# A change to a kernel

A Trainium2 kernel in raw Bass. Each change is traced through the code before it is run; then its result is given, and at the end why.

## The inputs

From the reference program:

~~~python
D_MODEL = 1024
BATCH = 1
SEQ = 1024
DEPTH = 2
GLA_HEADS = 4
GLA_DK = 32
GLA_DV = 64
GLA_RANK = 16
GLA_GATE_TEMP = 16.0
DIFF_HEADS = 4
DIFF_HD = 64
DIFF_DV = 2 * DIFF_HD
HGRN_HEADS = 4
HGRN_DK = 64
HGRN_DV = 64
CHUNK = 16
Q_BLOCK = 128
ROPE_THETA = 10000.0
EPS = 1e-6
F_FLOOR = 1e-30
GLA_W = GLA_HEADS * GLA_DV
DIFF_W = DIFF_HEADS * DIFF_DV
HGRN_W = HGRN_HEADS * HGRN_DV
MIX_W = GLA_W + DIFF_W + HGRN_W
IN_SIZES = (
    GLA_HEADS * GLA_DK, GLA_HEADS * GLA_DK, GLA_W, GLA_W, GLA_RANK, GLA_RANK,
    DIFF_HEADS * 2 * DIFF_HD, DIFF_HEADS * 2 * DIFF_HD, DIFF_W, DIFF_W,
    HGRN_HEADS * HGRN_DK, HGRN_HEADS * HGRN_DK, HGRN_HEADS * HGRN_DK, HGRN_W, HGRN_W,
)
IN_W = sum(IN_SIZES)
DEPTH_2 = 1
GRID_W = 64
CTX_LEN = 256
NA_HEADS = 8
NA_HEAD_DIM = 64
NA_WIDTH = NA_HEADS * NA_HEAD_DIM
NA_KH = 8
NA_KW = 16
DN_HEADS = 8
DN_DK = 64
DN_DV = 64
DN_QK_W = DN_HEADS * DN_DK
DN_WIDTH = DN_HEADS * DN_DV
DN_CONV_W = 2 * DN_QK_W + DN_WIDTH
DN_CHUNK = 64
def setup_inputs(seed=0):
    out = dict(first_inputs(seed))
    for name, value in second_inputs(seed + 1).items():
        if name != "x":
            out[name + "_2"] = value
    return out
def setup_inputs(seed=0):
    import zlib
    import numpy as np
    out = dict(_drawn_inputs(seed))
    spreads = {}
    factors = {'gla_ba_fwd': 2.727,
     'gla_ba_bwd': 2.929,
     'ctx_2': 8.0,
     'c_ctx_2': 4.718,
     'mod_b_2': 8.0,
     'norm_w_2': 8.0,
     'na_q_norm_2': 8.0,
     'na_k_norm_2': 8.0,
     'na_rpb_2': 8.0,
     'dn_A_log_2': 5.317,
     'dn_norm_w_2': 8.0,
     'w_o_na_2': 3.209}
    for name, (base, spread) in spreads.items():
        noise = np.random.default_rng([zlib.crc32(name.encode()), seed]).standard_normal(out[name].shape)
        drawn = base * np.exp(spread * noise) if base else spread * noise
        out[name] = jnp.asarray(drawn.astype(out[name].dtype))
    for name, factor in factors.items():
        out[name] = (out[name] * factor).astype(out[name].dtype)
    return out
~~~

## The kernel

This version passes the check below. Parts that the changes do not touch are left out, as marked.

~~~python
from contextlib import ExitStack
import math
import numpy as np
import concourse.bass as bass
from concourse import mybir
F32 = mybir.dt.float32
U32 = mybir.dt.uint32
F32R = mybir.dt.float32r
HIGH = 0xFFFFF000
ALU = mybir.AluOpType
ACT = mybir.ActivationFunctionType
AX = mybir.AxisListType.X
P = 128
D = 1024
T = 1024
NT = T // P
# ... lines 17 to 31 left out
def bc(ap, shape):
    return ap.broadcast_to(shape)
# ... lines 34 to 37 left out
        self.sem, self.base, self.total, self.step, self.name = sem, base, total, step, name
        self.given = 0
    def inc(self):
        self.given += 1
        return self.sem, self.step
# ... lines 43 to 45 left out
class Order:
    def __init__(self, engine, sem):
        self.engine, self.sem, self.n = engine, sem, 0
    def mark(self, instruction):
        instruction.then_inc(self.sem, 1)
        self.n += 1
        return self.sem, self.n
    def chain(self, instruction):
        self.engine.wait_ge(*self.mark(instruction))
class Kit:
    def __init__(self, nc, args, out, ctx):
# ... lines 57 to 60 left out
        self.vo = Order(nc.vector, nc.alloc_semaphore("dve_order"))
        self.so = Order(nc.scalar, nc.alloc_semaphore("act_order"))
        self.go = Order(nc.gpsimd, nc.alloc_semaphore("pool_order"))
        self.psum = ctx.enter_context(nc.psum_tensor("psum", [P, 8, 512], F32))
# ... lines 65 to 67 left out
    def at(self, name, shape, offset, dtype=F32):
# ... lines 69 to 71 left out
        return self.nc.dram_tensor(name, shape, F32, kind="Internal").ap()
class Stage:
    def __init__(self, k, name, bottom=None):
        self.k, self.nc, self.a, self.ps, self.ident, self.name = k, k.nc, k.a, k.psum, k.ident, name
        self.top = k.bottom if bottom is None else bottom
        self.borrowed = []
    def tile(self, name, shape, dtype=F32):
# ... lines 79 to 83 left out
    def event(self, kind, name, total):
        free, k = self.k.free[kind], self.k
        sem = free.pop(0) if free else k.nc.alloc_semaphore(f"{kind}_{len(k.spent)}")
        step = 16 if kind == "dma" else 1
# ... lines 88 to 125 left out
        for _ in by_time(*(paced(program(), start, step) for program, (_, start, step) in zip(programs, parts))):
            pass
    for s, _, _ in parts:
# ... lines 129 to 143 left out
        SP = self.nc.sync
# ... lines 145 to 151 left out
class Norm(Stage):
    def __init__(self, k, name, bottom, src, n, out, first, weight, shift=None):
        super().__init__(k, name, bottom)
        self.src, self.n, self.out, self.first, self.weight, self.shift = src, n, out, first, weight, shift
# ... lines 156 to 158 left out
        self.consts = self.event("dma", "consts", 1 if shift is None else 2)
# ... lines 160 to 164 left out
        SP = self.nc.sync
# ... lines 166 to 173 left out
    def act(self):
        S, high = self.nc.scalar, self.out[0]
        def split(t):
            S.wait_ge(*self.cutoff(t))
            cols = slice((self.first + t) * P, (self.first + t + 1) * P)
            S.activation(high[:, :, cols], self.cut[:, t % 2], ACT.Copy).then_inc(*self.high.inc())
        for t in range(self.n):
# ... lines 181 to 187 left out
            S.activation(self.rs[:, s:s + 1], self.rs[:, s:s + 1], ACT.Exp, scale=-0.5).then_inc(*self.rstd.inc())
# ... lines 189 to 192 left out
    def dve(self):
        V, low = self.nc.vector, self.out[1]
        V.wait_ge(*self.consts(self.consts.total - 1))
        def split(t):
# ... lines 197 to 201 left out
            V.tensor_scalar(self.cut[:, s].bitcast(U32), h_ps.bitcast(U32), HIGH, None, ALU.bitwise_and).then_inc(*self.cutoff.inc())
            V.wait_ge(*self.cutoff(t))
            cols = slice((self.first + t) * P, (self.first + t + 1) * P)
            V.tensor_tensor(low[:, :, cols], h_ps, self.cut[:, s], ALU.subtract).then_inc(*self.low.inc())
# ... lines 206 to 222 left out
        PE = self.nc.tensor
# ... lines 224 to 232 left out
class Project(Stage):
    def __init__(self, k, name, bottom, h_t, groups, w, width, dst, col0=0, row_of=lambda t: t * P, act_share=1):
        super().__init__(k, name, bottom)
        self.h_t, self.groups, self.w, self.width, self.dst, self.col0, self.row_of = h_t, groups, w, width, dst, col0, row_of
# ... lines 237 to 239 left out
        self.first = [sum(len(g) for g in groups[:c]) for c in range(len(groups) + 1)]
# ... lines 241 to 251 left out
    def sp(self):
        SP = self.nc.sync
        for c in range(len(self.groups)):
# ... lines 255 to 257 left out
            first = self.col0 + c * self.width
# ... lines 259 to 264 left out
        PE = self.nc.tensor
# ... lines 266 to 281 left out
    def dve_split(self):
        V = self.nc.vector
        for c in range(len(self.groups)):
# ... lines 285 to 289 left out
            V.tensor_scalar(self.cut[:].bitcast(U32), self.raw[:].bitcast(U32), HIGH, None, ALU.bitwise_and).then_inc(*self.cutoff.inc())
            yield self.start(c) + 2.7
            V.wait_ge(*self.cutoff(c))
            if c >= 2:
                V.wait_ge(*self.product(self.first[c - 1] - 1))
            V.tensor_tensor(self.wl[:, c % 2], self.raw[:], self.cut[:], ALU.subtract).then_inc(*self.low.inc())
    def dve_copies(self):
        V = self.nc.vector
        for j in range(self.items):
# ... lines 299 to 304 left out
            V.tensor_copy(self.y[:, j % 4, :], self.ps[:, j % 4, 0:self.width]).then_inc(*self.copied[1].inc())
# ... lines 306 to 309 left out
    def act_split(self):
        S = self.nc.scalar
        for c in range(len(self.groups)):
            yield self.start(c) + 2.6
            S.wait_ge(*self.cutoff(c))
            if c >= 2:
                S.wait_ge(*self.product(self.first[c - 1] - 1))
            S.activation(self.wh[:, c % 2], self.cut[:], ACT.Copy).then_inc(*self.high.inc())
    def act_copies(self):
        S = self.nc.scalar
        for j in range(self.items):
# ... lines 321 to 326 left out
            S.activation(self.y[:, j % 4, :], self.ps[:, j % 4, 0:self.width], ACT.Copy).then_inc(*self.copied[0].inc())
    def act_keeps(self):
        S = self.nc.scalar
        for j, (c, t) in enumerate(self.work):
            yield j + 1.3
            S.wait_ge(*self.copy_of(j))
            row, first = self.row_of(t), self.col0 + c * self.width
# ... lines 334 to 369 stand in the diff
            SP.dma_start(self.ba[:, 0:1], a["gla_ba_fwd"][layer:layer + 1, :].rearrange("a p -> p a")).then_inc(*c.inc())
            SP.dma_start(self.ba[:, 1:2], a["gla_ba_bwd"][layer:layer + 1, :].rearrange("a p -> p a")).then_inc(*c.inc())
            SP.dma_start(self.lbt[:, 3:4], bc(a["c_layers"][layer:layer + 1, 0:1], [P, 1])).then_inc(*c.inc())
            SP.dma_start(self.lbl[:].rearrange("p l t -> p (l t)"), a["hgrn_lb_logits"].rearrange("l (t p) -> p (l t)", p=P)).then_inc(*c.inc())
        for n in range(NT):
            nat, loaded = self.nats[:, n % 2], self.nat[n % 2]
            rows = self.p1[n * P:(n + 1) * P]
            if n >= 2:
                SP.wait_ge(*self.attended(n - 2))
            SP.dma_start(nat[:, 0:512], rows[:, 0:512]).then_inc(*loaded.inc())
            SP.dma_start(nat[:, 512:544], rows[:, GA:GA + 32]).then_inc(*loaded.inc())
            SP.dma_start(nat[:, 544:1568], rows[:, HQ:HQ + 1024]).then_inc(*loaded.inc())
            yield
    def woven(self, prepare, attend):
        for _ in prepare(0):
            yield
# ... lines 386 to 392 stand in the diff
        PE.wait_ge(*self.nat[n % 2](3 * (n // 2) + 2))
        if n:
            PE.wait_ge(*self.fed(n - 1))
        for j in range(2):
            last = PE.transpose(ps[0:16, 6, j * P:j * P + P], nat[:, 512 + 16 * j:528 + 16 * j], ident[:])
        last.then_inc(*self.at_turned.inc())
        for j in range(4):
            last = PE.transpose(ps[:, 7, j * P:j * P + P], nat[:, 800 + j * P:928 + j * P], ident[:])
        last.then_inc(*self.gates.inc())
        PE.wait_ge(*self.at_copied(n))
# ... lines 403 to 407 left out
        for j, col in enumerate((0, 544, 672, 128)):
            last = PE.transpose(ps[:, 6, j * P:j * P + P], nat[:, col:col + P], ident[:])
        last.then_inc(*self.qk_turned.inc())
        for _ in range(6):
# ... lines 412 to 417 left out
        for _ in range(2):
            yield
        PE.wait_ge(*self.kn_copied(n))
        for r in range(2):
            for j, (col, w, at) in enumerate(self.VCOL):
                last = PE.matmul(ps[:, 6 + r, at:at + w], self.kn[:, r, j * P:(j + 1) * P], nat[:, col:col + w], start=True, stop=True)
        last.then_inc(*self.updated.inc())
        yield
# ... lines 426 to 463 stand in the diff
        V.wait_ge(*self.floored(0))
        c(V.tensor_tensor(lb[:], lbl[:, 0, :], lbl[:, 1, :], ALU.add))
        c(V.reciprocal(lb[:], lb[:]))
        c(V.tensor_tensor(lb[:], lb[:], lbl[:, 1, :], ALU.mult))
# ... lines 468 to 471 left out
    def two(x):
        return x.rearrange("p (j t) -> p j t", j=2)
    @staticmethod
    def by_channels(x, j):
        return x.rearrange("p (r j t) -> p j r t", r=2, j=2)[:, j]
# ... lines 477 to 483 stand in the diff
        V.tensor_scalar(lt[:, 1, :], ps[:, 6, 384:512], self.ba[:, 1:2], None, ALU.add).then_inc(*self.biased.inc())
        yield
        V.wait_ge(*self.log_z(n))
        V.scalar_tensor_tensor(out=e[:, 0, :], in0=ps[:, 7, :], scalar=0.0, in1=z[:], op0=ALU.min, op1=ALU.subtract)
        V.scalar_tensor_tensor(out=e[:, 1, :], in0=ps[:, 7, :], scalar=0.0, in1=z[:], op0=ALU.max, op1=ALU.add).then_inc(*self.signs.inc())
        yield
        V.wait_ge(*self.log_a(n))
        c(V.scalar_tensor_tensor(out=lt[:], in0=lt[:], scalar=0.0, in1=two(f1[:, 0:256]), op0=ALU.min, op1=ALU.subtract))
        V.tensor_scalar(lg[:, :, 0, :], lt[:], 1.0 / 16.0, None, ALU.mult)
        yield
        V.wait_ge(*self.sig_f(n))
# ... lines 495 to 498 left out
        V.tensor_scalar(f1[:], f1[:], 2.0 ** -50, None, ALU.max).then_inc(*self.clamped.inc())
        V.wait_ge(*self.sig_k(n))
# ... lines 501 to 503 left out
        V.wait_ge(*self.log_f(n))
        for r, half in enumerate((slice(0, 256), slice(256, 512))):
            m = vo.mark(V.tensor_tensor(lg[:, r, 1:3, :], two(f1[:, half]), two(f2[:, half]), ALU.add))
        V.wait_ge(*m)
        if n:
            V.wait_ge(*self.spaced(LEVELS * n - 1))
            V.wait_ge(*self.edges(n - 1))
        for j in range(3):
            V.tensor_tensor_scan(out=b[:, 0, j, :], data0=self.one[:], data1=lg[:, 0, j, :], initial=0.0, op0=ALU.mult, op1=ALU.add)
            last = V.tensor_tensor_scan(out=b[:, 1, j, ::-1], data0=self.one[:], data1=lg[:, 1, j, ::-1], initial=0.0, op0=ALU.mult, op1=ALU.add)
        last.then_inc(*self.summed.inc())
        yield
        V.wait_ge(*self.summed(n))
        if n:
            V.wait_ge(*self.keys(n - 1))
        V.tensor_tensor(kd[:, 0], bc(b[:, 0, :, P - 1:P], [P, 3, P]), b[:, 0], ALU.subtract)
# ... lines 520 to 582 stand in the diff
        yield
        S.wait_ge(*self.gates(n))
        c(S.activation(z[:], ps[:, 7, :], ACT.Abs))
        c(S.activation(z[:], z[:], ACT.Exp, scale=-1.0))
        S.activation(z[:], z[:], ACT.Ln, bias=1.0).then_inc(*self.log_z.inc())
        S.wait_ge(*self.biased(n))
        c(S.activation(f1[:, 0:256], self.lt[:].rearrange("p j t -> p (j t)"), ACT.Abs))
        c(S.activation(f1[:, 0:256], f1[:, 0:256], ACT.Exp, scale=-1.0))
        S.activation(f1[:, 0:256], f1[:, 0:256], ACT.Ln, bias=1.0).then_inc(*self.log_a.inc())
# ... lines 592 to 599 stand in the diff
        S.activation(sg[:, 0, :], e[:, 0, :], ACT.Exp).then_inc(*self.sig_f.inc())
        S.activation(sg[:, 1, :], e[:, 1, :], ACT.Exp, scale=-1.0).then_inc(*self.sig_k.inc())
        yield
        yield
        S.wait_ge(*self.clamped(n))
        S.activation(f1[:], f1[:], ACT.Ln)
        S.activation(f2[:], f2[:], ACT.Ln, scale=2.0 ** 50).then_inc(*self.log_f.inc())
# ... lines 607 to 612 left out
        S.activation(kd[:], kd[:], ACT.Exp).then_inc(*self.edges.inc())
        yield
        for l in range(1, LEVELS + 1):
            if l == 3:
                S.wait_ge(*self.keys(n))
                S.activation(self.kn[:], ps[:, 6:8, 0:384], ACT.Copy).then_inc(*self.kn_copied.inc())
            S.wait_ge(*self.spaced(LEVELS * n + l - 1))
# ... lines 620 to 652 stand in the diff
    def __init__(self, k, layer, qd, u, gt, o, o_scan, bottom):
        super().__init__(k, f"states{layer}", bottom)
        self.qd, self.u, self.gt, self.o, self.o_scan = qd, u, gt, o, o_scan
        self.s = self.tile("s", [P, NT, 2, 512])
        self.state = self.event("dve", "state", 2 * (NT - 1))
        self.read, self.added = self.event("pe", "read", NT), self.event("dve", "added", NT)
        self.stored = self.event("dma", "stored", NT)
    def at(self, r, c):
        return 2 * ((c if r == 0 else NT - 1 - c) - 1) + r
    def dve(self):
        V, s, u, gt = self.nc.vector, self.s, self.u, self.gt
        for n in range(1, NT):
            for r, cur, prev in ((0, n, n - 1), (1, NT - 1 - n, NT - n)):
# ... lines 666 to 668 left out
                V.wait_ge(*self.state(self.at(r, prev)))
# ... lines 670 to 678 left out
    def pe(self):
        PE = self.nc.tensor
        for c in range(NT):
            rs = [r for r in range(2) if c != (0, NT - 1)[r]]
            for r in rs:
                PE.wait_ge(*self.state(self.at(r, c)))
# ... lines 685 to 692 left out
        SP = self.nc.sync
# ... lines 694 to 698 left out
class DiffPrepare(Stage):
# ... lines 700 to 702 left out
        t, sig = self.tile, self.event
# ... lines 704 to 706 left out
        self.cosines, self.first, self.turned, self.copied_v = (sig("dve", x, NT) for x in ("cosines", "first", "turned", "copied_v"))
# ... lines 708 to 716 left out
        SP = self.nc.sync
# ... lines 718 to 725 left out
    def dve(self):
        V = self.nc.vector
# ... lines 728 to 733 left out
        for n in range(NT):
# ... lines 735 to 743 left out
            V.tensor_tensor(yv[:, :, 0], yv[:, :, 0], tmp, ALU.subtract).then_inc(*self.first.inc())
# ... lines 745 to 750 left out
    def pool(self):
        G = self.nc.gpsimd
        for n in range(NT):
# ... lines 754 to 759 left out
            G.wait_ge(*self.first(n))
            G.tensor_tensor(tmp, xv[:, :, 0], sin, ALU.mult).then_inc(*self.sines2.inc())
    def pe(self):
        PE = self.nc.tensor
# ... lines 764 to 773 left out
    def act(self):
        S = self.nc.scalar
        for n in range(NT):
# ... lines 777 to 781 left out
            S.activation(self.tr[:, s, 0:512], self.ps[:, 2 * s], ACT.Copy).then_inc(*self.copied_s.inc())
# ... lines 783 to 788 left out
class DiffAttention(Stage):
# ... lines 790 to 793 left out
        t, sig, n = self.tile, self.event, self.STEPS
        self.q, self.kk, self.v = t("q", [P, 2, T]), t("kk", [P, 2, T]), t("v", [P, 2, NT, P])
        self.lv, self.lm, self.lt = t("lv", [P, 4, 64]), t("lm", [P, 4]), t("lt", [P, 1])
        self.nm, self.sm, self.rs = t("nm", [P, 2, 2]), t("sm", [P, 2, 2]), t("rs", [P, 2, 2])
        self.w, self.wt, self.o = t("w", [P, 2, 2, T]), t("wt", [P, 2, T]), t("o", [P, 2, NT, P])
        self.consts = sig("dma", "consts", 5)
# ... lines 800 to 802 left out
        self.scored, self.peaked, self.exped = sig("pe", "scored", 2 * n), sig("dve", "peaked", 2 * n), sig("act", "exped", 2 * n)
        self.combined, self.turned = sig("dve", "combined", n), sig("pe", "turned", n)
        self.copied_s, self.copied_v = sig("act", "copied_s", n), sig("dve", "copied_v", n)
        self.valued, self.o_copied = sig("pe", "valued", n), sig("act", "o_copied", n)
    def sp(self):
        SP, a, L = self.nc.sync, self.a, self.layer
        for j, name in enumerate(("diff_lq1", "diff_lk1", "diff_lq2", "diff_lk2")):
            SP.dma_start(self.lv[:, j], bc(a[name][L:L + 1, :], [P, 64])).then_inc(*self.consts.inc())
        with self.nc.allow_non_contiguous_dma(reason="one value per partition"):
            SP.dma_start(self.lt[:], bc(a["c_layers"][L:L + 1, 1:2], [P, 1])).then_inc(*self.consts.inc())
# ... lines 813 to 820 left out
    def pe(self):
        PE, ps = self.nc.tensor, self.ps
        def scores(n):
# ... lines 824 to 829 left out
            for half in range(2):
                for cc in range(2):
# ... lines 832 to 834 left out
                    if half:
                        last.then_inc(*self.scored.inc())
        def values(n):
# ... lines 838 to 840 left out
            if n >= 2:
                PE.wait_ge(*self.o_copied(n - 2))
# ... lines 843 to 864 left out
        V, c = self.nc.vector, self.k.vo.chain
# ... lines 866 to 900 left out
        S = self.nc.scalar
# ... lines 902 to 936 left out
class Merge1(Stage):
# ... lines 938 to 941 left out
        t, sig = self.tile, self.event
# ... lines 943 to 946 left out
        self.weight, self.consts = sig("dma", "weight", 1), sig("dma", "consts", 14)
# ... lines 948 to 957 left out
        SP, a, L = self.nc.sync, self.a, slice(self.layer, self.layer + 1)
# ... lines 959 to 985 left out
        G = self.nc.gpsimd
# ... lines 987 to 993 left out
        V, c = self.nc.vector, self.k.vo.chain
        V.wait_ge(*self.consts(13))
        c(V.tensor_scalar(self.hw[:, 256:768], self.hw[:, 256:768], self.dsc[:], None, ALU.mult))
        for _ in self.dve_gate(0):
# ... lines 998 to 1005 left out
    def dve_gate(self, n):
        V, c, s, e, o, ss, rs = self.nc.vector, self.k.vo.chain, n % 2, self.e, self.o, self.ss, self.rs
        heads = lambda x, a, b, w: x[:, a:b].rearrange("p (h d) -> p h d", d=w)
# ... lines 1009 to 1017 left out
        V.scalar_tensor_tensor(out=e[:], in0=self.g[:, s], scalar=0.0, in1=e[:], op0=ALU.min, op1=ALU.subtract).then_inc(*self.logs.inc())
# ... lines 1019 to 1034 left out
        V, s = self.nc.vector, n % 2
# ... lines 1036 to 1041 left out
        V.scalar_tensor_tensor(out=self.y[:, s], in0=self.y_ps(n), scalar=self.ys[:, s:s + 1], in1=self.pw[:], op0=ALU.mult, op1=ALU.mult).then_inc(*self.y_scaled.inc())
# ... lines 1043 to 1045 left out
        S = self.nc.scalar
        S.dma_start(self.wo[:], self.a["w_out"][self.layer].rearrange("(k p) n -> p k n", p=P)).then_inc(*self.weight.inc())
        for _ in self.act_gate(0):
# ... lines 1049 to 1060 left out
        S, c, e, s = self.nc.scalar, self.k.so.chain, self.e, n % 2
# ... lines 1062 to 1075 left out
        S, s = self.nc.scalar, n % 2
# ... lines 1077 to 1084 left out
        S.activation(ys, ys, ACT.Exp, scale=-0.5).then_inc(*self.y_rstd.inc())
# ... lines 1086 to 1089 left out
        PE, ps = self.nc.tensor, self.ps
# ... lines 1091 to 1112 left out
        self.mod, self.p2, self.bank = mod, p2, bank
        t, sig = self.tile, self.event
        self.ct, self.e, self.m, self.b = t("ct", [P, KT, 2]), t("e", [P, KT, 2]), t("m", [2, 3 * D]), t("b", [2, 3 * D])
        self.nw, self.w, self.z = t("nw", [2, D]), t("w", [P, 2, KT, 512]), t("z", [P, 1536])
        self.consts, self.zeros, self.kept = sig("dma", "consts", 4), sig("dma", "zeros", 3), sig("dma", "kept", 1)
# ... lines 1118 to 1121 left out
        SP, a = self.nc.sync, self.a
# ... lines 1123 to 1137 left out
        V, c, m, e, ct = self.nc.vector, self.k.vo.chain, self.m, self.e, self.ct
# ... lines 1139 to 1156 left out
        S = self.nc.scalar
# ... lines 1158 to 1166 left out
        PE = self.nc.tensor
# ... lines 1168 to 1181 left out
        t, sig = self.tile, self.event
        self.z, self.r, self.t, self.cm = t("z", [120, 160]), t("r", [120, 31]), t("t", [64, 120, 64]), t("cm", [64, 64])
        self.consts, self.padded_out, self.skew, self.back, self.kept = (sig("dma", x, n) for x, n in (("consts", 2), ("padded_out", 1), ("skew", 64), ("back", 1), ("kept", 16)))
        self.padded, self.masked = sig("pool", "padded", 1), sig("pool", "masked", 1)
    def sp(self):
        SP = self.nc.sync
# ... lines 1188 to 1208 left out
        G = self.nc.gpsimd
# ... lines 1210 to 1215 left out
class NaPrepare(Stage):
    def __init__(self, k, p2, na_t, bottom, bank):
        super().__init__(k, "na_prep", bottom)
        self.p2, self.na_t, self.bank = p2, na_t, bank
        t, sig, n = self.tile, self.event, NT2
# ... lines 1221 to 1223 left out
        self.consts = sig("dma", "consts", 2)
# ... lines 1225 to 1228 left out
        SP = self.nc.sync
# ... lines 1230 to 1240 left out
        V, c = self.nc.vector, self.k.vo.chain
# ... lines 1242 to 1260 left out
        PE = self.nc.tensor
# ... lines 1262 to 1270 left out
    def act(self):
        S = self.nc.scalar
        for n in range(NT2):
            yield 3 * n + 0.5
            s, parts = n % 2, self.parts[n]
            nh, bank, stored = 8 * parts, self.bank + 2 * s, self.stored[s]
# ... lines 1277 to 1293 left out
class NaAttention(Stage):
# ... lines 1295 to 1299 left out
        t, sig, n = self.tile, self.event, self.STEPS
        self.q, self.kk, self.v = t("q", [P, 2, T]), t("kk", [P, 2, T2]), t("v", [P, 2, NT2, P])
        self.bt, self.b5, self.cr = t("bt", [P, 2, 2, 14, 64]), t("b5", [P, 2, 2, 10, 64]), t("cr", [P, 10])
        self.sc, self.nm, self.sm, self.rs = t("sc", [P, 2, 896]), t("nm", [P, 2]), t("sm", [P, 2]), t("rs", [P, 2])
# ... lines 1304 to 1309 left out
        self.scored, self.turned, self.valued = (sig("pe", x, n) for x in ("scored", "turned", "valued"))
        self.context, self.exped, self.copied_s = (sig("act", x, n) for x in ("context", "exped", "copied_s"))
        self.biased, self.peaked, self.copied_v, self.inverted, self.o_copied = (sig("dve", x, n) for x in ("biased", "peaked", "copied_v", "inverted", "o_copied"))
    def step(self, n):
# ... lines 1314 to 1317 left out
        SP, p2 = self.nc.sync, self.p2
# ... lines 1319 to 1333 left out
        G = self.nc.gpsimd
# ... lines 1335 to 1342 left out
    def pe(self):
        PE, ps = self.nc.tensor, self.ps
        def scores(n):
            pair, _, t, t0, nt, _ = self.step(n)
# ... lines 1347 to 1360 left out
        def values(n):
            pair, h, t, t0, nt, _ = self.step(n)
# ... lines 1363 to 1387 left out
    def dve(self):
        V, c, ps, sc = self.nc.vector, self.k.vo.chain, self.ps, self.sc
        grid = lambda x: x.rearrange("p (y x) -> p y x", x=64)
        def biases(n):
            pair, h, t, _, nt, e0 = self.step(n)
# ... lines 1393 to 1434 left out
    def act(self):
        S, ps, sc = self.nc.scalar, self.ps, self.sc
# ... lines 1437 to 1471 left out
        t, sig = self.tile, self.event
        self.al, self.dt, self.gb, self.s = t("al", [P, 16]), t("dt", [P, 16]), t("gb", [P, NT2, 32]), [t(f"s{i}", [P, NT2, 16]) for i in range(4)]
        self.consts, self.loaded, self.stored = sig("dma", "consts", 2), sig("dma", "loaded", 2), sig("dma", "stored", 3)
# ... lines 1475 to 1477 left out
        SP, a, tokens = self.nc.sync, self.a, lambda r, n: self.p2[r:r + n * P, BETA:BETA + 32].rearrange("(n p) c -> p n c", p=P)
# ... lines 1479 to 1529 left out
class DeltaPrepare(Stage):
# ... lines 1531 to 1578 left out
    def dve_unit(self, u):
# ... lines 1580 to 1597 left out
        if part < 2:
            q, heads = self.normed.index(u), lambda t: t.rearrange("p (h d) -> p h d", d=64)
# ... lines 1600 to 1648 left out
class Delta(Stage):
    N = T2 // 64
    SETS = 3
    HALVES = (slice(0, 64), slice(64, P))
    ROUNDS = 5
# ... lines 1654 to 1686 left out
    def heads(t):
# ... lines 1688 to 1695 left out
    def nat(t):
# ... lines 1697 to 1701 left out
    def side(t, i, s):
# ... lines 1703 to 1707 left out
    def sides(t, i, s):
        return t.rearrange("p (b n s u) -> p b n s u", b=2, s=2, u=2 << i)[:, :, :, s]
    def mask(self, l):
# ... lines 1711 to 1777 left out
    def pe_chunk(self, c):
        PE, ps, s, R, Z, H, nat, grp, side, packed = self.nc.tensor, self.ps, c % self.SETS, self.ROUNDS, self.SETS, self.HALVES, self.nat, self.grp, self.side, self.packed
# ... lines 1780 to 1782 left out
        col = lambda bank, first, j, width: (bank, slice(first + width * j, first + width * j + width))
        at = lambda o, place: ps[H[o], place[0], place[1]]
# ... lines 1785 to 1903 left out
    def dve_chunk(self, c):
        V, ps, s, R, Z, h3, heads, grouped, per, sides = self.nc.vector, self.ps, c % self.SETS, self.ROUNDS, self.SETS, self.h3, self.heads, self.grouped, self.per, self.sides
        B, A = self.banks(c), 2 * self.SETS
        k_ = self.x[s][:, 512:1024]
        beta, g, ct, lt, dec, xm, xt = self.gb[c][:, 0:8], self.gb[c][:, 8:16], self.ct[s], self.lt[s], self.dec[s], self.xm[s], self.xt[s]
# ... lines 1909 to 1936 left out
        for i in range(R):
# ... lines 1938 to 1946 left out
            left, right = sides(xm[:], i, 0), sides(xt[:], i, 1)
# ... lines 1948 to 1974 left out
    def act_chunk(self, c):
        S, ps, s, R, Z, N, grouped = self.nc.scalar, self.ps, c % self.SETS, self.ROUNDS, self.SETS, self.N, self.grouped
        B, A, H = self.banks(c), 2 * self.SETS, self.HALVES
# ... lines 1978 to 2007 left out
        S.activation(self.wt[s][:], ps[:, B:B + 2, 0:256], ACT.Copy).then_inc(*self.w_copied.inc())
        yield 17.5
        S.wait_ge(*self.u_made(c))
        S.activation(self.um[s][:], ps[:, B, :], ACT.Copy).then_inc(*self.u_copied.inc())
# ... lines 2012 to 2016 left out
class Merge2(Stage):
# ... lines 2018 to 2033 left out
    def two(self, bank):
        return self.ps[:, bank:bank + 2].rearrange("p a n -> p (a n)")
# ... lines 2036 to 2062 left out
    def act(self):
# ... lines 2064 to 2068 left out
        def gate(n):
# ... lines 2070 to 2081 left out
            S.activation(self.rs[:, s], self.rs[:, s], ACT.Exp, scale=-0.5).then_inc(*self.rstd.inc())
        def o_copy(n):
# ... lines 2084 to 2086 left out
            S.activation(self.bt[:, 0:512], self.ps[:, 0], ACT.Copy).then_inc(*self.bt_s.inc())
        gate(0)
        o_copy(0)
        for n in range(NT):
# ... lines 2091 to 2096 left out
            S.activation(self.yt[:, 0:512], self.ps[:, 6], ACT.Copy).then_inc(*self.yt_s.inc())
# ... lines 2098 to 2107 left out
    def dve(self):
        V, c = self.nc.vector, self.k.vo.chain
        V.wait_ge(*self.consts(1))
        def gate(n):
            s = n % 2
            V.wait_ge(*self.logged(n))
            V.scalar_tensor_tensor(out=self.e[:, s], in0=self.z[:, s], scalar=0.0, in1=self.e[:, s], op0=ALU.min, op1=ALU.subtract).then_inc(*self.logs.inc())
# ... lines 2115 to 2134 left out
        for n in range(NT):
# ... lines 2136 to 2142 left out
            V.tensor_tensor(y, self.two(2), e[:, D:2 * D], ALU.mult).then_inc(*self.na_gated.inc())
            V.wait_ge(*self.dn_made(n))
            V.tensor_tensor(e[:, 2 * D:3 * D], self.two(4), e[:, 2 * D:3 * D], ALU.mult).then_inc(*self.dn_gated.inc())
# ... lines 2146 to 2157 left out
            V.tensor_tensor(y, self.two(6), self.mg[:], ALU.mult).then_inc(*self.scaled.inc())
# ... lines 2159 to 2161 left out
    def pe(self):
# ... lines 2163 to 2168 left out
        def branch(b, n, made):
# ... lines 2170 to 2198 left out
def constants():
# ... lines 2200 to 2202 left out
    pos = np.arange(T, dtype=f)
    ang = pos[:, None] * (f(10000.0) ** (-np.arange(0, 64, 2, dtype=f) / f(64)))[None, :]
    out["c_rope1"] = np.concatenate([np.cos(ang), np.sin(ang)], 1).astype(f)
    fr = f(10000.0) ** (-np.arange(16, dtype=f) / f(16))
    t = np.arange(T)
    row, col = (t // 64).astype(f)[:, None] * fr, (t % 64).astype(f)[:, None] * fr
    out["c_rope2"] = np.stack([np.cos(row), np.cos(col), np.sin(row), np.sin(col)], 1).reshape(T, 64).astype(f)
    m = [np.eye(P)]
# ... lines 2211 to 2217 stand in the diff
        bd[64 * (h % 2):64 * (h % 2) + 64, 256 + 64 * h:256 + 64 * h + 64] = 1
    out["c_heads"] = bd
    out["c_layers"] = np.stack([np.array([0.0, 1.0]), np.array([0.8 - 0.6 * math.exp(-0.3 * l) for l in range(DEPTH)]),
                                np.array([1.0 - (0.8 - 0.6 * math.exp(-0.3 * l)) for l in range(DEPTH)])], 1).astype(f)
    r = np.arange(64)
    k, c = r[:, None], r[None, :]
    z = np.zeros((64, 64))
    both = lambda a, b: np.block([[a, z], [z, b]])
# ... lines 2226 to 2228 left out
    levels = [((k >> b) == (c >> b)) & ((k >> (b - 1)) != (c >> (b - 1))) for b in range(1, 7)]
# ... lines 2230 to 2298 left out
~~~

## The check

Each version is built for the chip and then run in the instruction-level simulator with its race detector on. The run must end, and the outputs must be finite and agree with the reference within bounds. A version can fail by a data race, a semaphore race, a deadlock, NaN or inf, wrong values, a read of memory that it has not written, or a refusal by the build. The simulator fills memory that was never written with NaN and refuses most reads of bytes that still belong to an earlier tile.

## Change 1, to the kernel above

~~~diff
--- before.py
+++ after.py
@@ -334,36 +334,38 @@
             S.dma_start(self.dst[row:row + P, first:first + self.width], self.y[:, j % 4, :]).then_inc(*self.kept[j % 4].inc())
 class Scan(Stage):
     VCOL = ((256, 256, 0), (1312, P, 256), (1440, P, 384))
-    GROUPS = ((0, 0, 0), (1, 0, 4), (0, 4, 0), (1, 2, 4), (1, 4, 0), (1, 6, 2))
+    GLA_LEVELS, HGRN_LEVELS = 6, 7
     def __init__(self, k, layer, p1, qd, u, gt, o, bottom):
         super().__init__(k, f"scan{layer}", bottom)
         self.layer, self.p1, self.qd, self.u, self.gt, self.o = layer, p1, qd, u, gt, o
         t = self.tile
-        self.nats, self.lmask, self.heads, self.wa, self.ba = t("nats", [P, 2, 1568]), t("lmask", [P, 8, P]), t("heads", [P, 512]), t("wa", [16, 2, P]), t("ba", [P, 2])
+        self.nats, self.mask32, self.mask64, self.heads, self.wa, self.ba = t("nats", [P, 2, 1568]), t("mask32", [P, 6, 32]), t("mask64", [P, 7, 64]), t("heads", [P, 512]), t("wa", [16, 2, P]), t("ba", [P, 2])
         self.lbl, self.lb, self.oml, self.lbt, self.one = t("lbl", [P, 2, 2]), t("lb", [P, 2]), t("oml", [P, 2]), t("lbt", [P, 4]), t("one", [P, P])
-        self.at, self.lt, self.kt, self.qt, self.lg = t("at", [16, 2, P]), t("lt", [P, 2, P]), t("kt", [P, 2, 3, P]), t("qt", [P, 3, P]), t("lg", [P, 2, 3, P])
+        self.at, self.lt, self.kt, self.qts, self.lg = t("at", [16, 2, P]), t("lt", [P, 2, P]), t("kt", [P, 2, 3, P]), t("qts", [P, 2, 3, P]), t("lg", [P, 2, 3, P])
         self.b, self.z, self.e, self.sg, self.f1, self.f2 = t("b", [P, 2, 3, P]), t("z", [P, 512]), t("e", [P, 2, 512]), t("sg", [P, 2, 512]), t("f1", [P, 512]), t("f2", [P, 512])
         self.kd, self.kn, self.am = t("kd", [P, 2, 3, P]), t("kn", [P, 2, 384]), t("am", [P, 2, 512])
-        self.mks, self.mqs, self.d = t("mks", [P, 2, 8, 3, P]), t("mqs", [P, 2, 8, 3, P]), t("d", [P, 2, 2, 3, P])
+        self.near32, self.near64 = t("near32", [P, 4, 32]), t("near64", [P, 4, 64])
+        self.mks, self.mqs, self.d = t("mks", [P, 2, 8, 3, P]), t("mqs", [P, 2, 7, 3, P]), t("d", [P, 2, 2, 3, P])
         sig = self.event
-        self.consts = sig("dma", "consts", 8)
+        self.consts = sig("dma", "consts", 9)
         self.nat = [sig("dma", f"nat{s}", 3 * NT // 2) for s in range(2)]
         (self.at_turned, self.gates, self.lowrank, self.qk_turned, self.keys, self.updated, self.attended) = (
             sig("pe", x, NT) for x in ("at_turned", "gates", "lowrank", "qk_turned", "keys", "updated", "attended"))
-        self.scored = sig("pe", "scored", NT * 6)
+        self.scored = sig("pe", "scored", NT * 3)
         self.centred, self.floored = sig("dve", "centred", 1), sig("act", "floored", 1)
         (self.biased, self.signs, self.clamped, self.summed, self.faded_sums, self.faded, self.fed) = (
             sig("dve", x, NT) for x in ("biased", "signs", "clamped", "summed", "faded_sums", "faded", "fed"))
-        self.mixed, self.placed = sig("dve", "mixed", NT * 8), sig("dve", "placed", NT * 6)
-        (self.at_copied, self.log_z, self.log_a, self.qk_copied, self.sig_f, self.sig_k, self.log_f, self.edges, self.kn_copied, self.o_copied) = (
-            sig("act", x, NT) for x in ("at_copied", "log_z", "log_a", "qk_copied", "sig_f", "sig_k", "log_f", "edges", "kn_copied", "o_copied"))
+        self.mixed, self.placed = sig("dve", "mixed", NT * 8), sig("dve", "placed", NT * 3)
+        (self.at_copied, self.log_z, self.log_a, self.qk_copied, self.sig_f, self.sig_k, self.log_f, self.edges, self.kn_copied, self.o_copied, self.made32, self.made64) = (
+            sig("act", x, NT) for x in ("at_copied", "log_z", "log_a", "qk_copied", "sig_f", "sig_k", "log_f", "edges", "kn_copied", "o_copied", "made32", "made64"))
         self.grown = sig("act", "grown", NT * LEVELS)
         self.spaced = sig("pool", "spaced", NT * LEVELS)
     def sp(self):
         SP, a, layer = self.nc.sync, self.a, self.layer
         c = self.consts
         with self.nc.allow_non_contiguous_dma(reason="one value per partition"):
-            SP.dma_start(self.lmask[:], a["c_levels"]).then_inc(*c.inc())
+            SP.dma_start(self.mask32[:], a["c_levels32"]).then_inc(*c.inc())
+            SP.dma_start(self.mask64[:], a["c_levels64"]).then_inc(*c.inc())
             SP.dma_start(self.heads[:], a["c_heads"]).then_inc(*c.inc())
             SP.dma_start(self.wa[:, 0, :], a["gla_wa2_fwd"][layer]).then_inc(*c.inc())
             SP.dma_start(self.wa[:, 1, :], a["gla_wa2_bwd"][layer]).then_inc(*c.inc())
@@ -386,7 +388,7 @@
         for n in range(NT):
             yield from weave(attend(n), prepare(n + 1)) if n + 1 < NT else attend(n)
     def pe(self):
-        self.nc.tensor.wait_ge(*self.consts(7))
+        self.nc.tensor.wait_ge(*self.consts(8))
         yield from self.woven(self.pe_prepare, self.pe_attend)
     def pe_prepare(self, n):
         PE, ps, ident, nat = self.nc.tensor, self.ps, self.ident, self.nats[:, n % 2]
@@ -426,38 +428,59 @@
     def pe_attend(self, n):
         PE, ps = self.nc.tensor, self.ps
         nat, mk, mq = self.nats[:, n % 2], self.mks[:, n % 2], self.mqs[:, n % 2]
-        for g, (branch, l0, bank) in enumerate(self.GROUPS):
-            nl = 4 if branch == 0 else 2
-            PE.wait_ge(*self.mixed(8 * n + l0 + nl - 1))
-            if g == 0 and n:
-                PE.wait_ge(*self.placed(6 * n - 1))
-            if g == 1 and n:
-                PE.wait_ge(*self.o_copied(n - 1))
-            if g >= 2:
-                PE.wait_ge(*self.placed(6 * n + (0, 1, 2, 2)[g - 2]))
-            for l in range(l0, l0 + nl):
+        def queries(l):
+            return mq[:, l - 1] if l else self.qts[:, n % 2]
+        def score32(l, h, key, query, width, col):
+            rows = slice(32 * h, 32 * h + 32)
+            return PE.matmul(ps[key:key + width, h, col:col + width], mk[rows, l, 0, key:key + width], queries(l)[rows, 0, query:query + width],
+                             start=True, stop=True, tile_position=(32 * h, key))
+        def scores64(l, at, far):
+            for q in range(2):
+                for key in (0, 64):
+                    for r in range(2):
+                        rows, query, col = slice(64 * r, 64 * r + 64), 64 - key if far else key, 128 * at + 64 * q
+                        last = PE.matmul(ps[key:key + 64, 4 + r, col:col + 64], mk[rows, l, 1 + q, key:key + 64], queries(l)[rows, 1 + q, query:query + 64],
+                                         start=True, stop=True, tile_position=(64 * r, key))
+            return last
+        PE.wait_ge(*self.mixed(8 * n + 3))
+        if n:
+            PE.wait_ge(*self.made64(n - 1))
+        for l in range(4):
+            last = scores64(l, l, False)
+        last.then_inc(*self.scored.inc())
+        yield
+        PE.wait_ge(*self.mixed(8 * n + 7))
+        if n:
+            PE.wait_ge(*self.o_copied(n - 1))
+        for l in range(6):
+            for a in range(4):
                 for h in range(4):
-                    if branch == 0:
-                        rows, tile = slice(32 * h, 32 * h + 32), 0
-                        out = ps[:, bank + h, (l - l0) * P:(l - l0 + 1) * P]
-                    else:
-                        rows, tile = slice(64 * (h % 2), 64 * (h % 2) + 64), 1 + h // 2
-                        q4 = (l - l0) * 2 + h // 2
-                        out = ps[:, bank + h % 2, q4 * P:(q4 + 1) * P]
-                    last = PE.matmul(out, mk[rows, l, tile, :], mq[rows, l, tile, :], start=True, stop=True, tile_position=(rows.start, 0))
-            last.then_inc(*self.scored.inc())
+                    score32(l, h, 32 * a, 32 * a, 32, 32 * l)
+        for a in range(4):
+            for h in range(4):
+                score32(6, h, 32 * a, 32 * (a ^ 1), 32, 192 + 32 * (a ^ 1))
+        for key in (0, 64):
+            for h in range(4):
+                last = score32(7, h, key, 64 - key, 64, 192 + 64 - key)
+        last.then_inc(*self.scored.inc())
+        yield
+        PE.wait_ge(*self.placed(3 * n))
+        for l in range(4, 8):
+            last = scores64(l, l - 4, l == 7)
+        last.then_inc(*self.scored.inc())
+        for _ in range(4):
             yield
-        yield
-        PE.wait_ge(*self.placed(6 * n + 5))
+        PE.wait_ge(*self.made32(n))
+        PE.wait_ge(*self.made64(n))
         for h in range(8):
             col = 256 + 64 * h if h < 4 else 1312 + 64 * (h - 4)
-            last = PE.matmul(ps[:, 4, 64 * h:64 * h + 64], self.am[:, h // 4, (h % 4) * P:(h % 4 + 1) * P], nat[:, col:col + 64], start=True, stop=True)
+            last = PE.matmul(ps[:, 0, 64 * h:64 * h + 64], self.am[:, h // 4, (h % 4) * P:(h % 4 + 1) * P], nat[:, col:col + 64], start=True, stop=True)
         last.then_inc(*self.attended.inc())
         yield
     def dve(self):
         V, c = self.nc.vector, self.k.vo.chain
         lbl, lbt, lb = self.lbl, self.lbt, self.lb
-        V.wait_ge(*self.consts(7))
+        V.wait_ge(*self.consts(8))
         c(V.memset(self.one[:], 1.0))
         c(V.tensor_tensor(lbt[:, 0:2], lbl[:, 0, :], lbl[:, 1, :], ALU.max))
         V.tensor_tensor(lbl[:], lbl[:], bc(lbt[:, 0:2].unsqueeze(1), [P, 2, 2]), ALU.subtract).then_inc(*self.centred.inc())
@@ -477,7 +500,7 @@
     def dve_prepare(self, n):
         V, c, vo, ps, two = self.nc.vector, self.k.vo.chain, self.k.vo, self.ps, self.two
         mk, mq = self.mks[:, n % 2], self.mqs[:, n % 2]
-        lt, z, e, sg, f1, f2, lg, b, kd, kt, qt = self.lt, self.z, self.e, self.sg, self.f1, self.f2, self.lg, self.b, self.kd, self.kt, self.qt
+        lt, z, e, sg, f1, f2, lg, b, kd, kt, qt = self.lt, self.z, self.e, self.sg, self.f1, self.f2, self.lg, self.b, self.kd, self.kt, self.qts[:, n % 2]
         yield
         V.wait_ge(*self.lowrank(n))
         V.tensor_scalar(lt[:, 0, :], ps[:, 6, 256:384], self.ba[:, 0:1], None, ALU.add)
@@ -520,63 +543,67 @@
         V.tensor_tensor(kd[:, 1], bc(b[:, 1, :, 0:1], [P, 3, P]), b[:, 1], ALU.subtract).then_inc(*self.faded_sums.inc())
         V.wait_ge(*self.qk_copied(n))
         if n >= 2:
-            V.wait_ge(*self.scored(6 * (n - 2) + 5))
-        V.tensor_copy(mq[:, 0], qt[:])
+            V.wait_ge(*self.scored(3 * (n - 2) + 2))
         V.tensor_tensor(mk[:, 0], kt[:, 0], kt[:, 1], ALU.add).then_inc(*self.mixed.inc())
         yield
         V.wait_ge(*self.edges(n))
         dst = self.qd[:, n]
-        V.tensor_tensor(dst, dst, bc(qt[:].unsqueeze(1), [P, 2, 3, P]), ALU.mult)
+        V.tensor_tensor(dst, dst, bc(qt.unsqueeze(1), [P, 2, 3, P]), ALU.mult)
         V.tensor_tensor(kd[:], kd[:], kt[:], ALU.mult).then_inc(*self.faded.inc())
         for l in range(1, LEVELS + 1):
             yield
-            blk = self.blocks(l)
-            left, right = slice(0, (1 << l) // 2), slice((1 << l) // 2, 1 << l)
-            dk, kf, kb, mkl = blk(self.d[:, l % 2, 0]), blk(kt[:, 0]), blk(kt[:, 1]), blk(mk[:, l])
             V.wait_ge(*self.grown(LEVELS * n + l - 1))
-            V.tensor_tensor(mkl[:, :, left], dk[:, :, left], kf[:, :, left], ALU.mult)
-            V.tensor_tensor(mkl[:, :, right], dk[:, :, right], kb[:, :, right], ALU.mult)
-            V.tensor_tensor(mq[:, l], self.d[:, l % 2, 1], qt[:], ALU.mult).then_inc(*self.mixed.inc())
+            V.tensor_tensor(self.sides(mk[:, l], l, 0, 1 << l - 1, 1), self.sides(self.d[:, l % 2, 0], l, 0, 1 << l - 1, 1),
+                            self.sides(kt[:, 0], l, 0, 3 * P + (1 << l - 1), 1), ALU.mult)
+            V.tensor_tensor(mq[:, l - 1], self.d[:, l % 2, 1], qt, ALU.mult).then_inc(*self.mixed.inc())
             if l == 4:
                 V.wait_ge(*self.updated(n))
                 V.tensor_tensor(self.u[:, n, 0], ps[:, 6, :], self.heads[:], ALU.mult)
                 V.tensor_tensor(self.u[:, n, 1], ps[:, 7, :], self.heads[:], ALU.mult).then_inc(*self.fed.inc())
     @staticmethod
-    def blocks(l):
-        return lambda x: x.rearrange("p j (n b) -> p (j n) b", b=1 << l)
+    def sides(x, l, first, side, step):
+        half = 1 << l - 1
+        return bass.AP(tensor=x.tensor, offset=x.offset + first, ap=[x.ap[0], [2 * half, 3 * P // (2 * half)], [side, 2], [step, half]])
     def dve_attend(self, n):
         V, ps, vo = self.nc.vector, self.ps, self.k.vo
-        yield
-        for g, (branch, l0, bank) in enumerate(self.GROUPS):
-            V.wait_ge(*self.scored(6 * n + g))
-            if l0 == 0 and n:
-                V.wait_ge(*self.attended(n - 1))
-            nl = 4 if branch == 0 else 2
-            for l in range(l0, l0 + nl):
-                if branch == 0:
-                    sc = ps[:, bank:bank + 4, (l - l0) * P:(l - l0 + 1) * P]
-                    dst, shape = self.am[:, 0].rearrange("p (h t) -> p h t", h=4), [P, 4, P]
-                    mask = bc(self.lmask[:, l].unsqueeze(1), shape)
-                else:
-                    sc = ps[:, bank:bank + 2, (l - l0) * 256:(l - l0 + 1) * 256].rearrange("p r (h t) -> p r h t", h=2)
-                    dst, shape = self.am[:, 1].rearrange("p (h r t) -> p r h t", h=2, r=2), [P, 2, 2, P]
-                    mask = bc(self.lmask[:, l].unsqueeze(1).unsqueeze(1), shape)
-                if l == 0:
-                    placed = V.tensor_tensor(dst, sc, mask, ALU.mult)
-                else:
-                    placed = V.copy_predicated(dst, mask.bitcast(U32), sc)
-                if l < l0 + nl - 1:
-                    vo.chain(placed)
-            placed.then_inc(*self.placed.inc())
-            V.wait_ge(*self.placed(6 * n + g))
-            yield
+        def place32(l):
+            near, mask = self.near32[:], bc(self.mask32[:, l].unsqueeze(1), [P, 4, 32])
+            sc = ps[:, 0:4, 32 * l:32 * l + 32]
+            return V.copy_predicated(near, mask.bitcast(U32), sc) if l else V.tensor_tensor(near, sc, mask, ALU.mult)
+        def place64(l):
+            near, mask = self.near64[:].rearrange("p (q r) t -> p r q t", r=2), bc(self.mask64[:, l].unsqueeze(1).unsqueeze(1), [P, 2, 2, 64])
+            sc = ps[:, 4:6, l % 4 * 128:l % 4 * 128 + 128].rearrange("p r (q t) -> p r q t", q=2)
+            return V.copy_predicated(near, mask.bitcast(U32), sc) if l else V.tensor_tensor(near, sc, mask, ALU.mult)
+        yield
+        V.wait_ge(*self.scored(3 * n))
+        for l in range(4):
+            placed = place64(l)
+            if l < 3:
+                vo.chain(placed)
+        placed.then_inc(*self.placed.inc())
+        yield
+        V.wait_ge(*self.scored(3 * n + 1))
+        for l in range(self.GLA_LEVELS):
+            placed = place32(l)
+            if l < self.GLA_LEVELS - 1:
+                vo.chain(placed)
+        placed.then_inc(*self.placed.inc())
+        yield
+        V.wait_ge(*self.scored(3 * n + 2))
+        V.wait_ge(*self.placed(3 * n))
+        for l in range(4, self.HGRN_LEVELS):
+            placed = place64(l)
+            if l < self.HGRN_LEVELS - 1:
+                vo.chain(placed)
+        placed.then_inc(*self.placed.inc())
+        yield
     def act(self):
         S = self.nc.scalar
         S.wait_ge(*self.centred(0))
         S.activation(self.lbl[:], self.lbl[:], ACT.Exp).then_inc(*self.floored.inc())
         yield from self.woven(self.act_prepare, self.act_attend)
     def act_prepare(self, n):
-        S, c, ps, two = self.nc.scalar, self.k.so.chain, self.ps, self.two
+        S, c, ps, two, qt = self.nc.scalar, self.k.so.chain, self.ps, self.two, self.qts[:, n % 2]
         z, f1, f2, e, sg, b, kd, d = self.z, self.f1, self.f2, self.e, self.sg, self.b, self.kd, self.d
         S.wait_ge(*self.at_turned(n))
         S.activation(self.at[:], two(ps[0:16, 6, 0:256]), ACT.Copy).then_inc(*self.at_copied.inc())
@@ -592,8 +619,10 @@
         S.wait_ge(*self.qk_turned(n))
         if n:
             S.wait_ge(*self.mixed(8 * n - 1))
-        S.activation(self.qt[:, 0, :], ps[:, 6, 0:P], ACT.Copy, scale=32 ** -0.5)
-        S.activation(self.qt[:, 1:3, :], two(ps[:, 6, P:3 * P]), ACT.Copy)
+        if n >= 2:
+            S.wait_ge(*self.scored(3 * (n - 2) + 2))
+        S.activation(qt[:, 0, :], ps[:, 6, 0:P], ACT.Copy, scale=32 ** -0.5)
+        S.activation(qt[:, 1:3, :], two(ps[:, 6, P:3 * P]), ACT.Copy)
         S.activation(self.kt[:, :, 0, :], bc(ps[:, 6, 3 * P:4 * P].unsqueeze(1), [P, 2, P]), ACT.Copy).then_inc(*self.qk_copied.inc())
         yield
         S.wait_ge(*self.signs(n))
@@ -620,33 +649,45 @@
             S.activation(d[:, l % 2], d[:, l % 2], ACT.Exp).then_inc(*self.grown.inc())
             yield
     def act_attend(self, n):
-        S = self.nc.scalar
-        for _ in range(7):
-            yield
+        S, am = self.nc.scalar, self.am
+        am32 = am[:, 0].rearrange("p (h t) -> p h t", h=4)
+        am64 = am[:, 1].rearrange("p (h t) -> p h t", h=4)
+        yield
+        yield
+        yield
+        S.wait_ge(*self.placed(3 * n + 1))
+        m = self.k.so.mark(S.activation(am32, self.ps[:, 0:4, 192:320], ACT.Copy))
+        S.wait_ge(*m)
+        for a in range(0, P, 32):
+            last = S.activation(am32[a:a + 32, :, a:a + 32], self.near32[a:a + 32], ACT.Copy)
+        last.then_inc(*self.made32.inc())
+        yield
+        S.wait_ge(*self.placed(3 * n + 2))
+        for a in (0, 64):
+            S.activation(am64[a:a + 64, :, 64 - a:128 - a].rearrange("p (q r) t -> p r q t", r=2),
+                         self.ps[a:a + 64, 4:6, 384:512].rearrange("p r (q t) -> p r q t", q=2), ACT.Copy)
+        for a in (0, 64):
+            last = S.activation(am64[a:a + 64, :, a:a + 64], self.near64[a:a + 64], ACT.Copy)
+        last.then_inc(*self.made64.inc())
+        yield
+        yield
+        yield
         S.wait_ge(*self.attended(n))
-        S.activation(self.o[:, n], self.ps[:, 4, :], ACT.Copy).then_inc(*self.o_copied.inc())
+        S.activation(self.o[:, n], self.ps[:, 0, :], ACT.Copy).then_inc(*self.o_copied.inc())
         yield
     def pool(self):
-        G = self.nc.gpsimd
+        G, half = self.nc.gpsimd, lambda l: 1 << l - 1
         for n in range(NT):
             G.wait_ge(*self.summed(n))
             for l in range(1, LEVELS + 1):
-                B, s = 1 << l, l % 2
-                blk = self.blocks(l)
-                n3 = 3 * P // B
-                fwd, bwd = blk(self.b[:, 0]), blk(self.b[:, 1])
-                left, right = slice(0, B // 2), slice(B // 2, B)
-                rf = bc(fwd[:, :, B // 2 - 1:B // 2], [P, n3, B // 2])
-                rb = bc(bwd[:, :, B // 2:B // 2 + 1], [P, n3, B // 2])
-                dk, dq = blk(self.d[:, s, 0]), blk(self.d[:, s, 1])
+                s, b, sides, h = l % 2, self.b[:, 0], self.sides, half(l)
                 if l > 2:
                     G.wait_ge(*self.mixed(8 * n + l - 2))
                 elif n:
                     G.wait_ge(*self.mixed(8 * n - 1))
-                G.tensor_tensor(dk[:, :, left], rf, fwd[:, :, left], ALU.subtract)
-                G.tensor_tensor(dk[:, :, right], rb, bwd[:, :, right], ALU.subtract)
-                G.tensor_tensor(dq[:, :, left], bwd[:, :, left], rb, ALU.subtract)
-                G.tensor_tensor(dq[:, :, right], fwd[:, :, right], rf, ALU.subtract).then_inc(*self.spaced.inc())
+                G.tensor_tensor(sides(self.d[:, s, 0], l, 0, h, 1), sides(b, l, h - 1, 3 * P + 1, 0), sides(b, l, 0, 3 * P + h, 1), ALU.subtract)
+                G.tensor_tensor(sides(self.d[:, s, 1], l, 0, h, 1), sides(b, l, 3 * P, h - 3 * P, 1), sides(b, l, 3 * P + h, -3 * P - 1, 0),
+                                ALU.subtract).then_inc(*self.spaced.inc())
                 yield
 class States(Stage):
     CHANNELS = ((0, 0, 256), (1, 256, 384), (2, 384, 512))
@@ -2211,7 +2252,9 @@
     for b in range(1, LEVELS + 1):
         same = (i[:, None] >> b) == (i[None, :] >> b)
         m.append(same & ((i[:, None] >> (b - 1)) != (i[None, :] >> (b - 1))))
-    out["c_levels"] = np.stack(m, 1).astype(f)
+    levels = np.stack(m, 1).astype(f)
+    out["c_levels32"] = np.concatenate([levels[a:a + 32, 0:6, a:a + 32] for a in range(0, P, 32)], 0)
+    out["c_levels64"] = np.concatenate([levels[a:a + 64, 0:7, a:a + 64] for a in range(0, P, 64)], 0)
     bd = np.zeros((P, 512), f)
     for h in range(4):
         bd[32 * h:32 * h + 32, 64 * h:64 * h + 64] = 1
~~~

### Trace

1. The hunks in order.
   - Constructor: `lmask` splits into `mask32` [P,6,32] and `mask64` [P,7,64]. `qt` becomes the double-buffered `qts`; `near32` and `near64` are new; `mqs` has 7 levels. `consts` is 9, `scored` and `placed` are 3·NT, and `made32`/`made64` are new.
   - `sp`: two mask loads replace one.
   - `pe_attend`: scores become tiled blocks in banks 0-3 and 4-5, and the output moves from bank 4 to bank 0.
   - `dve`, `dve_prepare`: the wait becomes `consts(8)`, level 0 queries stay in `qts`, and `sides` access patterns replace `blocks`.
   - `dve_attend`: places into `near32`/`near64`.
   - `act_prepare`: an extra `scored` wait. `act_attend`: assembles `am`.
   - `pool`: two instructions per level instead of four.
   - `constants`: new mask arrays.

2. Counts. The DMAs on `c` are mask32, mask64, heads, two `wa`, two `ba`, `lbt`, `lbl`: nine, and `consts(8)` is the ninth. `scored` rises three times per n, as does `placed`; `made32` and `made64` once. `mixed` is level 0 plus seven levels, 8 per n. Words per partition: -1024 +640 +384 +384 -768 = -384, so space shrinks.

3. Do the `sides` patterns address the old elements? With h = 2^(l-1) and 3P = 384, l=3 gives h=4 and 48 blocks of 8.
   - Pool dk in0 has first 3, side 385, step 0: side 0 reads fwd[3] and side 1 reads 388 = bwd[4], the old `rf` and `rb`. In1 has first 0, side 388: fwd left, then bwd right.
   - Dq in0 has first 384, side -380: bwd left, then 4 = fwd right. In1 has first 388, side -385: bwd[4], then fwd[3].
   - At l=1 there are 192 blocks of 2, inner count 1; at l=7, 3 blocks of 128. All offsets stay inside the 768-element row.
   - DVE's `kt` pattern reads kf left at 0 and kb right at 384+h, as before.
   Every pattern has partition plus three dims, keeps `x.ap[0]` in dim 0, and never steps partitions later, as the Trainium skill's SBUF page demands. A negative step already occurs in `[::-1]`.

4. Score coverage in banks 0-3. Levels 0-5 fill columns 32l to 32l+32, up to 192. Level 6 sends key block a to column 192+32(a^1); level 7 sends key 0 to 256:320 and key 64 to 192:256. For a=0, columns 224:320 are written and 192:224 are not. Is the unwritten diagonal used? `S.activation(am32, self.ps[:, 0:4, 192:320], ACT.Copy)` copies it, then `S.wait_ge(*m)` orders the four `near32` copies that replace exactly those diagonal blocks. Its value never reaches a matmul. Earlier content of those columns comes from `Project`, `ps[:, j % 4, 0:self.width]`; the actual width is in an omitted line. After n=0, bank 0 holds the output and the others hold their earlier content. A small exposure remains if the first-layer width is under 320.

5. Banks 4-5. Group 0 puts levels 0-3 at 128l+64q; group 2 puts levels 4-7 at the same places. Level 7 with `far` takes query 64-key into columns 384:512, all partitions written. Head 2q+r lands in bank 4+r, column q, matching `(q r)` in both `near64` and `am64`. Far copies target 64-a and near copies target a, so they are disjoint.

6. Masks. `levels` is [128,8,128]; diagonal slices joined on axis 0 give [128,6,32] and [128,7,64], matching partition 32a+i. Level 6 for GLA across 32-blocks and level 7 across 64-blocks are wholly ones, so no mask is needed there. Level 0 multiplies and therefore writes all of `near`, before any predicated copy.

7. PSUM collision between row tiles? GLA row tile 32h writes only bank h, and HGRN row tile 64r only bank 4+r. Different column tiles of one width in one bank use disjoint partitions, which the Trainium skill's PSUM page permits. Every score and output matmul is a single `start=True`, so cleared bits harm no sum. Tile positions match operand starts in {0,32,64,96}.

8. Ordering between engines, n to n+1. Group 0 rewrites banks 4-5 after `made64(n)`, itself after `placed(3n+2)`. Group 1 rewrites 0-3 after `o_copied(n)`. Group 2 waits `placed(3n)`, covering DVE's group 0 reads. The output overwrites bank 0 after `made32(n)`, which follows DVE's reads through `placed(3n+1)`. `am` is rewritten by ACT after its own `attended(n)` wait. `near32` is rewritten after `scored(3n+4)`, whose PE work waited `o_copied(n)`; `near64` after `scored(3n+3)`, which waited `made64(n)`. All close.

9. Does `qts` slot n%2 get overwritten while PE reads level 0? ACT waits `scored(3(n-2)+2)`, after groups 0 and 1 of n-2. DVE readers of that slot precede `mixed(8n-1)`. PE sees the new slot through `mixed`, which follows `qk_copied`. At n=2 the wait is `scored(2)`, the last of n=0: right.

10. Can the woven queues deadlock? The `weave` body is omitted; taking one turn each, the attend rounds are PE 0, 1, 2, output 6; DVE 1, 2, 3; ACT 3, 4, output copy 7. Every wait looks to the same or an earlier round: DVE group g at round g+1 waits PE round g, PE group 2 at round 2 waits DVE round 1, `made64` at 4 waits DVE 3. Preparation of n+1 waits on `scored` of n-1 only, already issued. No cycle shows.

11. Chaining. DVE chains all but the last place; the last carries `placed`, and `V.wait_ge(*self.placed(3 * n))` precedes level 4's rewrite of `near64`. ACT's far and near `am64` writes do not overlap, and the last one's increment covers the FIFO. `act_prepare` and DVE both use the same `qts[:, n % 2]` slot.

12. Forecast: a pass. The riskiest new access is the copy of the unwritten PSUM diagonal, made harmless by the wait on `m` and the `near32` overwrites. A residual chance lies in that stale read if its columns were never written, and in the omitted weave and builder checks.

Verdict before the run: it passes the check (chance of passing: 82 in 100).

### Result

The version passed the check. It also gave the right result on a Trainium2 chip.

## Why change 1 passed

A near version failed with a data race:

~~~text
PsumBankConflict: PSUM bank conflict (core 0): Activation READ(psum) and the earlier DVE READ(psum) both use PSUM bank 0, partitions 0-31, and nothing orders them: the earlier instruction is DVE instruction #163 and engine Activation is only synchronized with DVE instructions through #159.
Prior Instruction I-5372 : DVE CopyPredicated wait:S[dve_order]>=19 out=[dt.float32@scan0_near32_45_3401_set:[[128, 128], [1, 128]]] in=[dt.uint32@scan0_mask32_21_3377_set+96:[[192, 128], [0, 4], [1, 32]], dt.float32@psum_set+96:[[4096, 128], [512, 4], [1, 32]]]  update:S[dve_order]++1
[cut]
~~~

From that version to this one:

~~~diff
--- before.py
+++ after.py
@@ -655,17 +655,16 @@
         yield
         yield
-        S.wait_ge(*self.scored(3 * n + 1))
-        S.activation(am32, self.ps[:, 0:4, 192:320], ACT.Copy)
         yield
         S.wait_ge(*self.placed(3 * n + 1))
+        m = self.k.so.mark(S.activation(am32, self.ps[:, 0:4, 192:320], ACT.Copy))
+        S.wait_ge(*m)
         for a in range(0, P, 32):
             last = S.activation(am32[a:a + 32, :, a:a + 32], self.near32[a:a + 32], ACT.Copy)
         last.then_inc(*self.made32.inc())
-        S.wait_ge(*self.scored(3 * n + 2))
+        yield
+        S.wait_ge(*self.placed(3 * n + 2))
         for a in (0, 64):
             S.activation(am64[a:a + 64, :, 64 - a:128 - a].rearrange("p (q r) t -> p r q t", r=2),
                          self.ps[a:a + 64, 4:6, 384:512].rearrange("p r (q t) -> p r q t", q=2), ACT.Copy)
-        yield
-        S.wait_ge(*self.placed(3 * n + 2))
         for a in (0, 64):
             last = S.activation(am64[a:a + 64, :, a:a + 64], self.near64[a:a + 64], ACT.Copy)
~~~

The easiest break is two engines reading one PSUM bank at once. DVE's `place32` reads `ps[:, 0:4, 32 * l:32 * l + 32]`; ACT's far copy reads `self.ps[:, 0:4, 192:320]`. The columns differ but the banks are the same, 0-3. The rule is on the PSUM skill page: ScalarE and VectorE must not access one bank × quadrant together, reads against reads and disjoint columns included. The message applies it too.

Here `S.wait_ge(*self.placed(3 * n + 1))` precedes the ACT copy, and the last of DVE's six placements, each of the first five chained, carries that increment. `S.wait_ge(*self.placed(3 * n + 2))` does the same for banks 4-5.

The near version waited for `scored(3 * n + 1)`, a PE increment, so ACT and DVE were released by the same event. Its message names DVE #163, a `CopyPredicated` reading `psum_set+96` through `mask32_set+96`, which is level 3 (32·3 = 96), while Activation was synchronized with DVE only through #159. The Activation instruction is cut; likely it is the `192:320` copy. The near version's banks 4-5 copy behind `scored(3 * n + 2)` had the same gap; the message does not name it.

`near32` overwrites the copy's diagonal directly afterwards; the mark `m` and its wait order the two.

The trace in hindsight. Step 8 came closest: it records `made32(n)` "follows DVE's reads through `placed(3n+1)`" and `made64(n)` after `placed(3n+2)`, but only to protect PE's rewrites. No step asks whether ACT and DVE read one bank together; step 7 asks about collisions only between row tiles.

Step 10, "waits on `scored` of n-1 only", is too wide: `act_prepare(n+1)` also waits `mixed(8n+7)`, and `pe_prepare(n+1)` waits `fed(n)`. These belong to preparation n, so no cycle follows.

Step 12's "riskiest new access" is the stale diagonal, not the shared-bank read that broke the near version.

Steps 4 and 10 rested on omitted lines (Project's width, `weave`); the pass settles both doubts, as no refusal or deadlock occurred.

To carry over. When a change gives ScalarE a PSUM read of banks that VectorE is also reading, check that one of the two waits on the other's last read there, not merely both on the matmul that filled them, even if the columns are disjoint.
